# A change to a kernel

A Trainium2 kernel in raw Bass. Each change is traced through the code before it is run; then its result is given, and at the end why.

## The inputs

From the reference program:

~~~python
D_MODEL = 2048
BATCH = 1
SEQ = 256
DEPTH = 1
CHUNK = 64
Q_BLOCK = 128
D_PLE = 256
EPS = 1e-6
POOL_WIDTH = D_MODEL // 2
POOL_WINDOWS = (2, 4, 8, 16)
POOL_GROUPS = len(POOL_WINDOWS)
POOL_GROUP_WIDTH = POOL_WIDTH // POOL_GROUPS
V_HEAD = 128
MLA_HEADS = (D_MODEL // 2) // V_HEAD
MLA_WIDTH = MLA_HEADS * V_HEAD
QK_NOPE = 128
QK_ROPE = 64
QK_HEAD = QK_NOPE + QK_ROPE
Q_LORA = 512
KV_LORA = 512
ROPE_THETA = 10000.0
MIX_WIDTH = POOL_WIDTH + MLA_WIDTH
IN_COLS = POOL_WIDTH + Q_LORA + KV_LORA + QK_ROPE
PEER_HEADS = 8
PEER_NKEYS = 128
PEER_EXPERTS = PEER_NKEYS * PEER_NKEYS
PEER_DKEY = 256
PEER_HALF = PEER_DKEY // 2
PEER_TOPK = 16
PEER_TOK_BLOCK = 128
N_ATT_HEADS = 8
HEAD_DIM = 128
ATT_WIDTH = N_ATT_HEADS * HEAD_DIM
MOBA_BLOCK = 256
MOBA_TOPK = 3
Q_CHUNK = 128
N_SGU_GROUPS = 8
SGU_GROUP_DIM = 128
SGU_WIDTH = N_SGU_GROUPS * SGU_GROUP_DIM
SGU_CHUNK = 128
IN_WIDTH = 4 * ATT_WIDTH + 3 * SGU_WIDTH + 2 * D_MODEL
NEG_INF = -1e30
def setup_inputs(seed=0):
    out = dict(first_inputs(seed))
    for name, value in second_inputs(seed + 1).items():
        if name != "x":
            out[name + "_2"] = value
    return out
def setup_inputs(seed=0):
    import zlib
    import numpy as np
    out = dict(_drawn_inputs(seed))
    spreads = {}
    factors = {'mix_norm_gain': 3.028,
     'q_lat_gain': 8.0,
     'kv_lat_gain': 6.671,
     'q_norm_gain': 8.0,
     'k_norm_gain': 7.377,
     'ple_norm_gain': 193.078,
     'norm_g_2': 8.0,
     'q_norm_g_2': 34.932,
     'k_norm_g_2': 90.876,
     'sgu_norm_g_2': 24.292,
     'b_spatial_2': 9.861,
     'ffn_norm_gain': 4.114}
    for name, (base, spread) in spreads.items():
        noise = np.random.default_rng([zlib.crc32(name.encode()), seed]).standard_normal(out[name].shape)
        drawn = base * np.exp(spread * noise) if base else spread * noise
        out[name] = __import__('jax').numpy.asarray(drawn.astype(out[name].dtype))
    for name, factor in factors.items():
        out[name] = (out[name] * factor).astype(out[name].dtype)
    return out
~~~

## The kernel

This version passes the check below. Parts that the changes do not touch are left out, as marked.

~~~python
from contextlib import ExitStack
import numpy as np
import concourse.bass as bass
from concourse import mybir
F32, F32R = mybir.dt.float32, mybir.dt.float32r
I32, U32 = mybir.dt.int32, mybir.dt.uint32
ALU, ACT = mybir.AluOpType, mybir.ActivationFunctionType
AX = mybir.AxisListType.X
S = 256
NT = 2
D = 2048
DK = 16
EPS = 1e-6
POOL_W, POOL_WINDOWS = 1024, (2, 4, 8, 16)
NH, QN, QR, LORA = 8, 128, 64, 512
# ... lines 16 to 19 left out
CW = 2048
NC = 512
RAW = 4
# ... lines 23 to 38 stand in the diff
KEYS = 41
C_IN, C_ROPE, C_POOL, C_UQ, C_UKV, C_OUT, C_KEYS, C_PQ, C_PROJ, C_GATE, C_IN2, C_MERGE, C_OUT2, CHUNKS = (
# ... lines 41 to 46 stand in the diff
               ("b_spatial", 8), ("q_nope", 1), ("k_nope", 1)):
# ... lines 48 to 57 left out
SIGNALS = (
    "hi_done", "lo_done", "used", "evac0", "evac1", "consts",
    "turned", "turned_hi", "turned_lo", "squared", "mean_ok", "root_ok", "rstd_ok", "angle_ok", "sin_ok",
    "lat_T", "lat_hi", "lat_lo", "lat_sq", "lat_mean", "lat_root",
    "pool_mm", "pool_hi", "pool_lo", "ypool_mm", "ypool_hi", "ypool_lo",
# ... lines 63 to 69 stand in the diff
    "pv2_mm", "pv2_out", "att_T", "att_hi", "att_lo", "ws_ok",
    "gelu_ok", "sgu_sq", "sgu_ok", "silu_b", "sgu_mm", "sgu_out", "sgu_gated", "sgu_T", "sgu_hi", "sgu_lo",
    "merged_ok", "v_step",
    "load_x", "load_cols", "load_rows", "load_pos", "load_pool_op", "load_p", "load_ffn", "load_ws", "load_out",
)
def build(nc, x, cols, rows, positions, ffn_gain, pool_op, p_t, w_spatial_t, weights, expert_u, expert_v, out):
    with ExitStack() as ctx:
        def sb(name, shape, dt=F32):
            return ctx.enter_context(nc.sbuf_tensor(name, shape, dt))
        def placed():
            return -(-nc.sbuf_base // 32) * 32
        def over(name, base, at, shape, dt=F32R):
            return nc.alloc_sbuf_tensor_at(name, [128] + shape, dt, offset=base + 4 * at)
# ... lines 83 to 89 stand in the diff
        xT_at = placed()
        xT = sb("xT", [128, 2, DK * S], F32R)
        h = sb("h", [128, NT, D])
        W_at = placed()
        W = sb("W", [128, 20736])
        colv = sb("colv", [128, N_COLS])
        rowv = sb("rowv", [128, N_ROWS])
        ident = sb("ident", [128, 128])
# ... lines 98 to 101 left out
        st = sb("st", [128, 96])
        idx = sb("idx", [128, NT, 128], I32)
        gate = sb("gate", [128, NT, 128])
        act = sb("act", [128, NT, 128])
        ps = ctx.enter_context(nc.psum_tensor("ps", [128, 8, 512], F32))
        def w(at, *shape):
            n = int(np.prod(shape))
            v = W[:, at:at + n]
            if len(shape) == 2:
                v = v.rearrange("p (a b) -> p a b", a=shape[0])
            elif len(shape) == 3:
                v = v.rearrange("p (a b c) -> p a b c", a=shape[0], b=shape[1])
            return v
        def row(name, n):
            return rowv[:, ROWS[name]:ROWS[name] + n]
        def heads(ap, n):
            return ap.rearrange("p (h d) -> p h d", h=n)
        def per_head(ap, n, d):
            return ap.unsqueeze(2).broadcast_to([128, n, d])
        def per_dim(ap, n, d):
            return ap.unsqueeze(1).broadcast_to([128, n, d])
        def two(ap, g):
            return ap[:, 2 * g:2 * g + 2, :].rearrange("p k s -> p (k s)")
# ... lines 125 to 137 left out
        KH, KL = over("KH", W_at, 16384, [CW]), over("KL", W_at, 18432, [CW])
        xn = w(0, NT, D)
# ... lines 140 to 155 stand in the diff
        wsT = W[:, 18432:18432 + AW]
        q2T, k2T = W[:, 14336:16384], W[:, 16384:18432]
# ... lines 158 to 165 left out
        def split_into(c):
            return (KH[:, :], KL[:, :]) if c == C_KEYS else (whi[:, c % SPL, :], wlo[:, c % SPL, :])
        def banks_of(b):
            return 2 * (b % 2)
        def evac_of(b):
            return sem[f"evac{b % 2}"], b // 2 + 1
        class Topk:
            def __init__(self, nh, at):
# ... lines 174 to 185 left out
                self.part_f = [piece(16) for _ in range(2)]
                self.e_f = [piece(16) for _ in range(2)]
                self.best_u, self.top_u = best_u.bitcast(U32), top_u.bitcast(U32)
# ... lines 189 to 201 stand in the diff
            g.affine_select(out=ident[:, :], in_=tmp[:, 0:128], compare_op=ALU.is_equal, fill=0.0, base=0,
# ... lines 203 to 207 left out
                            pattern=[[-1, 128]], channel_multiplier=1).then_inc(sem["consts"], 1)
# ... lines 209 to 238 stand in the diff
        def tensor_program(pe):
            def matmul3(o, a, b, start, stop):
# ... lines 241 to 247 stand in the diff
                pe.wait_ge(sem["lo_done"], c + 1)
                hi, lo = whi[:, c % SPL, :], wlo[:, c % SPL, :]
                nk = 4 if cols_n == NC else DK
                for k in range(nk):
                    for t in range(NT):
# ... lines 253 to 259 stand in the diff
                for qn in range(n_q):
                    block_step(b, c + qn, qn, n_q, **kw)
            def turn(bank, src, g, signal):
                for k in range(2):
                    for t in range(NT):
                        m = pe.transpose(ps[:, bank, (2 * k + t) * 128:(2 * k + t + 1) * 128], src(t, 2 * g + k), ident[:, :])
                m.then_inc(signal, 1)
            def h_of(t, k):
                return h[:, t, k * 128:(k + 1) * 128]
            def entry(e, part, src=h_of):
                for g in (2 * part, 2 * part + 1):
                    if g >= 4:
                        pe.wait_ge(sem["turned_lo"], 8 * e + g - 3)
                    turn(4 + g % 4, src, g, sem["turned"])
# ... lines 274 to 292 left out
            pe.wait_ge(sem["squared"], 2)
# ... lines 294 to 308 left out
            pe.wait_ge(sem["lo_done"], C_POOL + 1)
# ... lines 310 to 321 left out
            pe.transpose(ps[:, 4, 0:128], ident[:, :], ident[:, :]).then_inc(sem["used"], 1)
# ... lines 323 to 383 left out
            for n in range(4):
                block_step(B_OUT + n, C_OUT + 8 + 2 * n, 0, 2, q0=8)
                if n:
                    pe.wait_ge(evac_of(B_OUT + n - 1)[0], evac_of(B_OUT + n - 1)[1])
                    entry(E_FFN, n - 1)
                block_step(B_OUT + n, C_OUT + 9 + 2 * n, 1, 2, q0=8)
            pe.wait_ge(sem["lo_done"], C_KEYS + 1)
            pe.wait_ge(sem["turned_lo"], 8 * E_FFN + 5)
            pe.transpose(ps[:, 4, 0:128], ident[:, :], ident[:, :]).then_inc(sem["used"], 1)
            def query_step(i):
                if i == 0:
                    entry_ready(E_FFN, 0)
                if i < 3:
# ... lines 397 to 435 stand in the diff
                    b = B_PROJ + 2 * c + n
                    pe.wait_ge(evac_of(b - 2)[0], evac_of(b - 2)[1])
                    for t in range(NT):
                        for k in range(2):
                            cs = slice((n * 2 + k) * NC, (n * 2 + k + 1) * NC)
# ... lines 441 to 462 stand in the diff
            entry(E_PLE, 1)
            for n in range(4):
                for qn in range(4):
# ... lines 466 to 470 left out
                    if n == 3 and qn in (1, 2, 3):
                        if qn == 1:
                            pe.wait_ge(sem["squared"], 6)
# ... lines 474 to 597 left out
        def scalar_program(a):
# ... lines 599 to 608 stand in the diff
                    bank = ps[:, 4 + g % 4, :]
                    a.wait_ge(sem["turned"], 8 * e + g + 1)
                    if GAINS[e] is None:
                        a.activation(two(xh, g), bank, ACT.Copy).then_inc(sem["turned_hi"], 1)
# ... lines 613 to 617 left out
            def square_rows(e, t):
                if t == 0:
                    a.wait_ge(sem["turned_lo"], 8 * e + 8)
                if t:
                    a.wait_ge(sem["squared"], 2 * e + 1)
                a.activation(junk, h[:, t, :], ACT.Square, accum_out=st[:, RSTD + t:RSTD + t + 1]).then_inc(sem["squared"], 1)
# ... lines 624 to 649 left out
            a.wait_ge(sem["used"], C_ROPE + 1)
# ... lines 651 to 701 left out
            a.wait_ge(sem["used"], C_OUT)
            for (dst, g, gain), n in zip(puts, (2, 4, 6, 8, 10, 12)):
                a.wait_ge(sem["head_T"], n)
                s = 1.0 if gain is None else colv[:, gain:gain + 1]
                a.activation(dst[:, g * 512:(g + 1) * 512], ps[:, 4 + g % 4, :], ACT.Copy, scale=s).then_inc(sem["head_put_a"], 1)
# ... lines 707 to 715 left out
            for k in range(0, NH, 2):
                a.wait_ge(sem["prob_T"], k + 1)
                a.activation(pT[:, k, :], ps[:, 4 + k % 4, 0:384], ACT.Copy).then_inc(sem["prob_put_a"], 1)
            a.wait_ge(sem["used"], C_UKV + 4)
            for g in range(NH // 2):
                a.wait_ge(sem["pv_mm"], g + 1)
                a.activation(two(xh[:, 8:16, :], g), ps[:, 6 + g % 2, :], ACT.Copy).then_inc(sem["pv_hi"], 1)
            for n in range(4):
                split(34 + 2 * n)
                if n:
# ... lines 726 to 732 stand in the diff
                if i == 1:
                    entry(E_FFN, 3, C_KEYS + 1)
                    square_rows(E_FFN, 0)
                if i == 2:
                    square_rows(E_FFN, 1)
# ... lines 738 to 812 stand in the diff
                a.wait_ge(sem["used"], last + 1)
# ... lines 814 to 817 left out
                m.then_inc(evac_of(b)[0], 1)
# ... lines 819 to 923 left out
            for n in range(4):
# ... lines 925 to 930 left out
                a.wait_ge(*evac_of(B_OUT2 + n))
                for t in range(NT):
                    a.dma_start(out[t * 128:(t + 1) * 128, n * NC:(n + 1) * NC], h[:, t, n * NC:(n + 1) * NC]).then_inc(sem["load_out"], 16)
            a.wait_ge(sem["load_out"], 16 * 4 * NT)
        def vector_program(v):
            steps = [0]
            def own(ins):
                ins.then_inc(sem["v_step"], 1)
                steps[0] += 1
                return steps[0]
            def settled(n=None):
                v.wait_ge(sem["v_step"], n or steps[0])
# ... lines 943 to 949 stand in the diff
                    v.wait_ge(sem["turned_hi"], 8 * e + g + 1)
                    if GAINS[e] is None:
                        v.tensor_tensor(two(xl, g), bank, two(xh, g).bitcast(F32), ALU.subtract).then_inc(sem["turned_lo"], 1)
# ... lines 953 to 958 left out
            def row_rstd(e):
                ss = st[:, RSTD:RSTD + NT]
                v.wait_ge(sem["squared"], 2 * e + 2)
                v.tensor_scalar(ss, ss, 1.0 / D, EPS, ALU.mult, ALU.add).then_inc(sem["mean_ok"], 1)
                v.wait_ge(sem["root_ok"], e + 1)
                v.reciprocal(ss, ss).then_inc(sem["rstd_ok"], 1)
                v.wait_ge(sem["rstd_ok"], e + 1)
            def scaled_out(b, c, dst, scale, cols_n=NC):
                v.wait_ge(sem["used"], c + 1)
                for t in range(NT):
                    m = v.tensor_scalar(dst(t), ps[:, banks_of(b) + t, 0:cols_n], st[:, scale + t:scale + t + 1], None, ALU.mult)
                m.then_inc(evac_of(b)[0], 1)
            def residual_in(b, c, at):
                v.wait_ge(sem["used"], c + 1)
# ... lines 973 to 975 left out
            def angles():
# ... lines 977 to 980 left out
                ang, turns = tmp[:, 256:320].rearrange("p (t f) -> p t f", t=NT), tmp[:, 320:384].rearrange("p (t f) -> p t f", t=NT)
# ... lines 982 to 1135 left out
            for t in range(NT):
# ... lines 1137 to 1140 left out
                v.tensor_tensor(prob[t], prob[t], per_head(sums, NH, (t + 1) * 128), ALU.mult).then_inc(sem["prob_ok"], 1)
# ... lines 1142 to 1144 left out
            for g in range(NH // 2):
                v.wait_ge(sem["pv_hi"], g + 1)
                v.tensor_tensor(two(xl[:, 8:16, :], g), ps[:, 6 + g % 2, :], two(xh[:, 8:16, :], g).bitcast(F32),
                                ALU.subtract).then_inc(sem["pv_lo"], 1)
# ... lines 1149 to 1155 left out
            def query_step(i):
                split(43 + i)
                if i == 1:
                    entry(E_FFN, 3)
                if i == 3:
                    row_rstd(E_FFN)
# ... lines 1162 to 1168 stand in the diff
            v.wait_ge(sem["load_ffn"], 16)
# ... lines 1170 to 1177 stand in the diff
                        lambda s_, o, i: v.max_index(i[:, 0:8], o[:, 0:8], s_),
# ... lines 1179 to 1190 left out
            def best_experts(tk, best, best_f, idx_out, gate_out, between, signal):
# ... lines 1192 to 1205 left out
                for j in range(2):
# ... lines 1207 to 1214 left out
                    own(v.tensor_reduce(tk.e_f[j].rearrange("p h a -> p (h a)"), cand.rearrange("p h a b -> p (h a) b"), AX, ALU.add))
                settled()
                own(v.scalar_tensor_tensor(tk.e_f[0], tk.e_f[0], float(NKEYS), tk.e_f[1], ALU.mult, ALU.add))
# ... lines 1218 to 1254 stand in the diff
            best1_fv = best1_f.rearrange("p (n a b) -> p n a b", n=NH, a=2)
            def keys_later(n):
                best_keys(one_head, s1[:, n * 256:(n + 1) * 256].rearrange("p (h a b) -> p h a b", h=1, a=2),
                          best1v[:, n:n + 1], best1_fv[:, n:n + 1], nothing)
# ... lines 1259 to 1331 stand in the diff
                peer_in(1, 0, b)
            entry(E_PLE, 0)
            entry(E_PLE, 1)
            for n in range(4):
# ... lines 1336 to 1344 left out
                cs = slice(n * NC, (n + 1) * NC)
                v.wait_ge(*evac_of(B_GATE + n))
# ... lines 1347 to 1417 left out
            def merge_step(n, i):
                c, b = C_MERGE + 12 * n + i, B_MERGE + 4 * n
                cs = slice(n * NC, (n + 1) * NC)
                split(c + 1)
                if i == 5:
                    v.wait_ge(sem["used"], c + 1)
# ... lines 1424 to 1428 left out
                    v.wait_ge(sem["used"], c + 1)
# ... lines 1430 to 1486 left out
def kernel(**inputs):
# ... lines 1488 to 1502 left out
    weights = np.concatenate([blocks_of(w_in[:, :D]), rope[None], pool, blocks_of(a["w_uq"]), blocks_of(a["w_ukv"]),
# ... lines 1504 to 1514 left out
    for g, win in enumerate(POOL_WINDOWS):
        for t in range(S):
            lo = max(0, t - win + 1)
            pool_op[lo:t + 1, g, t] = f32(1) / f32(t + 1 - lo)
            pool_op[t, g, t] -= f32(1)
    arrays = dict(
        x=a["x"][0], cols=cols, rows=rows, positions=a["positions"].reshape(NT, 128).T, ffn_gain=a["ffn_norm_gain"][None],
        pool_op=pool_op.reshape(NT, 128, 4 * S).transpose(1, 0, 2).reshape(128, NT * 4 * S),
        p_t=a["p"][0, 0].T.reshape(2, 128, S).transpose(1, 0, 2).reshape(128, 2 * S),
        w_spatial_t=a["w_spatial_2"].transpose(2, 0, 1).reshape(128, 8 * 128),
        weights=weights, expert_u=a["expert_u"], expert_v=a["expert_v"])
# ... lines 1526 to 1532 left out
~~~

## The check

Each version is built for the chip and then run in the instruction-level simulator with its race detector on. The run must end, and the outputs must be finite and agree with the reference within bounds. A version can fail by a data race, a semaphore race, a deadlock, NaN or inf, wrong values, a read of memory that it has not written, or a refusal by the build. The simulator fills memory that was never written with NaN and refuses most reads of bytes that still belong to an earlier tile.

## Change 1, to the kernel above

~~~diff
--- before.py
+++ after.py
@@ -23,16 +23,27 @@
 SPL = 2
 GR = 8
 UNITS = 16
-LAG = 2
+LAG = 1
 DIAGS = 8
 TAIL = UNITS - LAG
-ROW_ORDER = [(kind, unit, j) for p in range(UNITS) for j in range(16) for kind, unit in (("u", p + LAG), ("v", p)) if unit < UNITS]
+ROW_ORDER = ([("u", unit, j) for unit in range(LAG) for j in range(16)]
+             + [(kind, unit, j) for p in range(UNITS) for j in range(16) for kind, unit in (("u", p + LAG), ("v", p)) if unit < UNITS])
 ROW_AT = {what: n for n, what in enumerate(ROW_ORDER)}
-EARLY = 2
-SCHEDULE = (["d", "", "", "d", "", "", "", "d", "", "d", "", "s", "s"],
-            ["dr", "r", "dr", "r", "r", "dr", "r", "dr", "r", "r", "sr", "r", "s"],
-            ["dr", "r", "dr", "r", "r", "dr", "r", "dr", "r", "r", "sr", "r", "s"],
-            ["p"] + ["r"] * 12)
+FEW_ROWS = 48
+LAST_ROWS = 16
+SCHEDULE = (["d", "", "", "d", "", "", "", "d", "", "d", "", "", ""],
+            ["rw", "rs", "rd", "r", "rd", "r", "rd", "rr", "rd", "rr", "r", "rr", "r"],
+            ["rw", "rs", "r", "ro", "r", "r", "r", "rr", "r", "rr", "r", "rr", "r"],
+            ["rw", "r", "r", "ro", "r", "r", "r", "rr", "r", "rr", "r", "rr", "r"])
+def slot_of_row(n):
+    if n < FEW_ROWS:
+        return n % 4
+    if n >= len(ROW_ORDER) - LAST_ROWS:
+        return (0, 1, 4, 5, 6, 7)[n % 6]
+    return n % GR
+SLOT_OF = [slot_of_row(n) for n in range(len(ROW_ORDER))]
+ROW_ROUND = [SLOT_OF[:n + 1].count(SLOT_OF[n]) for n in range(len(ROW_ORDER))]
+ROW_BEFORE = [max((m for m in range(n) if SLOT_OF[m] == SLOT_OF[n]), default=None) for n in range(len(ROW_ORDER))]
 NEG = -1e30
 Z_W = D + QR
 RSTD = 0
@@ -41,6 +52,10 @@
     0, 16, 17, 18, 21, 25, 41, 42, 58, 60, 76, 132, 180, 196)
 B_IN, B_ROPE, B_UQ, B_UKV, B_POOL, B_OUT, B_PQ, B_PROJ, B_GATE, B_IN2, B_MERGE, B_OUT2 = (
     0, 4, 5, 8, 12, 16, 20, 24, 28, 32, 46, 62)
+TWO_RAW = range(C_PQ + 6, C_GATE + 2)
+RAW_OF = [c % 2 if c in TWO_RAW else c % RAW for c in range(CHUNKS)]
+RAW_ROUND = [RAW_OF[:c + 1].count(RAW_OF[c]) for c in range(CHUNKS)]
+RAW_BEFORE = [max((b for b in range(c) if RAW_OF[b] == RAW_OF[c]), default=None) for c in range(CHUNKS)]
 E_MIX, E_FFN, E_PLE, E_NORM2, E_MERGED = range(5)
 COLS, _at = {}, 0
 for _n, _w in (("mix", 16), ("ffn", 16), ("ple", 16), ("norm2", 16), ("pool_scale", 8), ("q_lat", 4), ("kv_lat", 4),
@@ -63,7 +78,7 @@
     "head_sq", "head_mean", "head_root", "heads_ok", "head_T", "head_put_v", "head_put_a",
     "score_mm", "score_masked", "score_max", "score_exp", "prob_ok", "prob_T", "prob_put_v", "prob_put_a",
     "pv_mm", "pv_hi", "pv_lo",
-    "proj_mm", "query_T", "query_hi", "query_lo", "query_mm", "query_out", "pT_hi", "pT_lo", "chosen", "early_used",
+    "proj_mm", "query_T", "query_hi", "query_lo", "query_mm", "query_out", "pT_hi", "pT_lo", "chosen",
     "idx1_ok", "u_used", "v_used", "tail_used", "gate_in", "gate_exp", "act_ok", "w_ok", "diag_ok", "peer_in", "emb_ok",
     "grp_sq", "grp_mean", "grp_root", "grp_ok", "silu_a", "head2_T", "head2_put_v", "head2_put_a",
     "score2_mm", "score2_masked", "score2_max", "score2_exp", "prob2_ok", "prob2_T", "prob2_put_v", "prob2_put_a",
@@ -83,7 +98,6 @@
         sem = {n: ctx.enter_context(nc.semaphore(n)) for n in SIGNALS}
         landed = [ctx.enter_context(nc.semaphore(f"landed{r}")) for r in range(RAW)]
         row_in = [ctx.enter_context(nc.semaphore(f"row_in{r}")) for r in range(GR)]
-        early_in = [ctx.enter_context(nc.semaphore(f"early_in{r}")) for r in range(2)]
         raw = sb("raw", [128, RAW, CW])
         whi = sb("whi", [128, SPL, CW], F32R)
         wlo = sb("wlo", [128, SPL, CW], F32R)
@@ -140,16 +154,15 @@
         ffn_row = W[:, 14336:14336 + D]
         qb = w(4096, NT, NC)
         qh, ql = over("qh", W_at, 6144, [4, S]), over("ql", W_at, 7168, [4, S])
-        s0 = [W[:, 5120:5120 + NC], W[:, 8192:8192 + NC]]
+        s0 = [W[:, 5120:5120 + NC], W[:, 5632:5632 + NC]]
         s1 = W[:, 12288:12288 + D]
-        pTs = w(10752, 2, S)
-        pTh, pTl = over("pTh", W_at, 11264, [2, S]), over("pTl", W_at, 11776, [2, S])
+        pTs = w(6144, 2, S)
+        pTh, pTl = over("pTh", W_at, 6656, [2, S]), over("pTl", W_at, 7168, [2, S])
         proj = w(16384, NT, D)
-        early = [W[:, 8704:8704 + D], ffn_row]
         xT_rows = over("xT_rows", xT_at, 0, [4, D], F32)
-        slots = [xT_rows[:, r, :] for r in range(4)] + [W[:, 4096 + r * D:4096 + (r + 1) * D] for r in range(4)]
-        diag = w(14848, DIAGS, 128)
-        best1, best1_f = W[:, 14336:14592], W[:, 14592:14848]
+        slots = [W[:, 8192:8192 + D], W[:, 10240:10240 + D], raw[:, 2, :], raw[:, 3, :]] + [xT_rows[:, r, :] for r in range(4)]
+        diag = w(14336, DIAGS, 128)
+        best1, best1_f = W[:, 15360:15616], W[:, 15616:15872]
         junk = ps[:, 4:8, :].rearrange("p a b -> p (a b)")
         sg = tmp[:, :].rearrange("p (t n) -> p t n", t=NT)
         B = w(0, NT, 7 * AW)
@@ -189,13 +202,26 @@
         two_heads = Topk(2, 0)
         one_head = Topk(1, 256)
         s_now = tmp[:, 0:256]
+        def rows_used(eng, n):
+            kind, unit, j = ROW_ORDER[n]
+            if kind == "u":
+                eng.wait_ge(sem["u_used"], 16 * unit + j + 1)
+            else:
+                eng.wait_ge(sem["v_used"], 16 * unit + j + 1)
+                if unit >= TAIL:
+                    eng.wait_ge(sem["tail_used"], 16 * (unit - TAIL) + j + 1)
+        def row_landed(eng, n):
+            eng.wait_ge(row_in[SLOT_OF[n]], 16 * ROW_ROUND[n])
         def sync_program(sp):
             for t in range(NT):
                 sp.dma_start(h[:, t, :], x[t * 128:(t + 1) * 128, :]).then_inc(sem["load_x"], 16)
             for c in range(CHUNKS):
-                if c >= RAW:
-                    sp.wait_ge(sem["used"], c - RAW + 1)
-                sp.dma_start(raw[:, c % RAW, :], weights[c]).then_inc(landed[c % RAW], 16)
+                if RAW_BEFORE[c] is not None:
+                    sp.wait_ge(sem["lo_done"], RAW_BEFORE[c] + 1)
+                if c == TWO_RAW.stop:
+                    for slot in (2, 3):
+                        rows_used(sp, max(n for n in range(len(ROW_ORDER)) if SLOT_OF[n] == slot))
+                sp.dma_start(raw[:, RAW_OF[c], :], weights[c]).then_inc(landed[RAW_OF[c]], 16)
         def gpsimd_program(g):
             g.memset(tmp[:, 0:128], 1.0).then_inc(sem["consts"], 1)
             g.wait_ge(sem["consts"], 1)
@@ -209,30 +235,19 @@
             def gather(dst, table, t, c, signal):
                 g.indirect_dma_start(dst, None, table[:, :],
                                      bass.IndirectOffsetOnAxis(idx[:, t, c:c + 1], 0)).then_inc(signal, 16)
-            for r in range(EARLY * 16):
-                g.wait_ge(sem["chosen"], 1)
-                if r >= 2:
-                    g.wait_ge(sem["early_used"], r - 1)
-                gather(early[r % 2], expert_u, 0, r, early_in[r % 2])
-            g.wait_ge(sem["early_used"], EARLY * 16)
-            g.wait_ge(sem["pT_lo"], 1)
-            g.wait_ge(sem["query_out"], 8)
-            g.wait_ge(evac_of(B_PROJ + 3)[0], evac_of(B_PROJ + 3)[1])
-            g.wait_ge(evac_of(B_PROJ + 2)[0], evac_of(B_PROJ + 2)[1])
-            g.wait_ge(sem["chosen"], 4)
+            g.wait_ge(sem["lo_done"], TWO_RAW.start)
             for n, (kind, unit, j) in enumerate(ROW_ORDER):
-                if n >= GR:
-                    kind0, unit0, j0 = ROW_ORDER[n - GR]
-                    if kind0 == "u":
-                        g.wait_ge(sem["u_used"], 16 * (unit0 - LAG) + j0 + 1)
-                    else:
-                        g.wait_ge(sem["v_used"], 16 * unit0 + j0 + 1)
-                        if unit0 >= TAIL:
-                            g.wait_ge(sem["tail_used"], 16 * (unit0 - TAIL) + j0 + 1)
-                if kind == "u" and unit >= NH and j == 0:
-                    g.wait_ge(sem["idx1_ok"], unit - NH + 1)
+                if ROW_BEFORE[n] is not None:
+                    rows_used(g, ROW_BEFORE[n])
+                if n == FEW_ROWS:
+                    g.wait_ge(sem["used"], C_PROJ)
+                if kind == "u" and j == 0:
+                    if unit >= NH:
+                        g.wait_ge(sem["idx1_ok"], unit - NH + 1)
+                    elif unit % 2 == 0:
+                        g.wait_ge(sem["chosen"], unit // 2 + 1)
                 t, c = unit // NH, 16 * (unit % NH) + j
-                gather(slots[n % GR], expert_u if kind == "u" else expert_v, t, c, row_in[n % GR])
+                gather(slots[SLOT_OF[n]], expert_u if kind == "u" else expert_v, t, c, row_in[SLOT_OF[n]])
             g.wait_ge(sem["load_ws"], 16)
             g.affine_select(out=heads(wsT, 8), in_=heads(wsT, 8), compare_op=ALU.is_ge, fill=0.0, base=0,
                             pattern=[[0, 8], [1, 128]], channel_multiplier=-1).then_inc(sem["ws_ok"], 1)
@@ -241,7 +256,7 @@
                 pe.matmul(o, a[0], b[0], start=start, stop=False)
                 pe.matmul(o, a[0], b[1], start=False, stop=False)
                 return pe.matmul(o, a[1], b[0], start=False, stop=stop)
-            def block_step(b, c, qn, n_q, q0=0, cols_n=NC, lhs=None):
+            def block_step(b, c, qn, n_q, q0=0, cols_n=NC, lhs=None, bank=None):
                 lh, ll = lhs or (xh, xl)
                 if qn == 0 and b >= 2:
                     pe.wait_ge(evac_of(b - 2)[0], evac_of(b - 2)[1])
@@ -253,7 +268,7 @@
                         s = slice(t * 128, (t + 1) * 128)
                         cs = slice(k * cols_n, (k + 1) * cols_n)
                         ks = q0 + qn * 4 + k
-                        m = matmul3(ps[:, banks_of(b) + t, 0:cols_n], (lh[:, ks, s], ll[:, ks, s]), (hi[:, cs], lo[:, cs]),
+                        m = matmul3(ps[:, (banks_of(b) if bank is None else bank) + t, 0:cols_n], (lh[:, ks, s], ll[:, ks, s]), (hi[:, cs], lo[:, cs]),
                                     start=(qn == 0 and k == 0), stop=(qn == n_q - 1 and k == nk - 1))
                 m.then_inc(sem["used"], 1)
             def block(b, c, n_q, **kw):
@@ -397,39 +412,35 @@
                     entry_ready(E_FFN, i)
                 if i == 3:
                     entry_ready(E_FFN, 3)
-                block_step(B_PQ + i // 4, C_PQ + i, i % 4, 4)
+                block_step(B_PQ + i // 4, C_PQ + i, i % 4, 4, bank=0)
                 if i == 1:
                     pe.wait_ge(evac_of(B_OUT + 3)[0], evac_of(B_OUT + 3)[1])
                     entry(E_FFN, 3)
             def query_turn(n):
                 pe.wait_ge(evac_of(B_PQ + n)[0], evac_of(B_PQ + n)[1])
                 if n == 0:
-                    pe.wait_ge(sem["squared"], 4)
+                    pe.wait_ge(evac_of(B_OUT + 3)[0], evac_of(B_OUT + 3)[1])
                 else:
-                    pe.wait_ge(sem["query_lo"], 2 * n)
+                    pe.wait_ge(sem["query_out"], 2 * n)
                 for g in range(2):
-                    turn(4 + g, lambda t, k: qb[:, t, k * 128:(k + 1) * 128], g, sem["query_T"])
+                    for k in range(2):
+                        for t in range(NT):
+                            m = pe.transpose(ps[:, 2 + g, (2 * k + t) * 128:(2 * k + t + 1) * 128],
+                                             qb[:, t, (2 * g + k) * 128:(2 * g + k + 1) * 128], ident[:, :])
+                    m.then_inc(sem["query_T"], 1)
             def query_scores(n):
                 pe.wait_ge(sem["query_lo"], 2 * n + 2)
                 for t in range(NT):
-                    if n:
-                        pe.wait_ge(sem["query_out"], 2 * n - 1 + t)
                     for k in range(4):
                         s = slice(t * 128, (t + 1) * 128)
                         c = slice((4 * n + k) * 128, (4 * n + k + 1) * 128)
-                        m = matmul3(ps[:, 6 + t, k * 128:(k + 1) * 128], (qh[:, k, s], ql[:, k, s]), (KH[:, c], KL[:, c]), start=True, stop=True)
+                        m = matmul3(ps[:, 2 + t, k * 128:(k + 1) * 128], (qh[:, k, s], ql[:, k, s]), (KH[:, c], KL[:, c]), start=True, stop=True)
                     m.then_inc(sem["query_mm"], 1)
-            for i in range(4):
-                query_step(i)
-            query_turn(0)
-            query_scores(0)
-            for n in range(1, 4):
-                for i in range(4 * n, 4 * n + 4):
-                    query_step(i)
-                query_turn(n)
-                query_scores(n)
-            pe.wait_ge(sem["pT_lo"], 1)
-            for c in range(2):
+            def proj_step(c):
+                if c == 0:
+                    pe.wait_ge(sem["pT_lo"], 1)
+                    pe.wait_ge(sem["query_out"], 8)
+                    pe.wait_ge(evac_of(B_PQ + 3)[0], evac_of(B_PQ + 3)[1])
                 pe.wait_ge(sem["lo_done"], C_PROJ + c + 1)
                 hi, lo = whi[:, (C_PROJ + c) % SPL, :], wlo[:, (C_PROJ + c) % SPL, :]
                 for n in range(2):
@@ -441,22 +452,35 @@
                             m = matmul3(ps[:, banks_of(b) + t, :], (pTh[:, k, t * 128:(t + 1) * 128], pTl[:, k, t * 128:(t + 1) * 128]),
                                         (hi[:, cs], lo[:, cs]), start=(k == 0), stop=(k == 1))
                     m.then_inc(sem["proj_mm"] if n == 0 else sem["used"], 1)
-            pe.wait_ge(sem["query_out"], 8)
-            pe.wait_ge(sem["query_lo"], 8)
-            pe.wait_ge(evac_of(B_PROJ + 2)[0], evac_of(B_PROJ + 2)[1])
-            pe.wait_ge(evac_of(B_PROJ + 3)[0], evac_of(B_PROJ + 3)[1])
+            for n in range(3):
+                for i in range(4 * n, 4 * n + 4):
+                    query_step(i)
+                query_turn(n)
+                query_scores(n)
+            pe.wait_ge(sem["squared"], 4)
             for unit in range(UNITS):
                 t = unit // NH
                 banks = range(4) if unit < TAIL else range(2)
+                if unit == NH:
+                    pe.wait_ge(evac_of(B_PROJ + 2)[0], evac_of(B_PROJ + 2)[1])
+                    pe.wait_ge(evac_of(B_PROJ + 3)[0], evac_of(B_PROJ + 3)[1])
                 for j in range(16):
                     n, i = ROW_AT["v", unit, j], 16 * unit + j
                     pe.wait_ge(sem["diag_ok"], i + 1)
-                    pe.wait_ge(row_in[n % GR], 16 * (n // GR + 1))
+                    row_landed(pe, n)
                     for b in banks:
                         last = UNITS - 1 if b < 2 else TAIL - 1
-                        m = pe.matmul(ps[:, (4 if t == 0 else 0) + b, :], diag[:, i % DIAGS, :], slots[n % GR][:, b * NC:(b + 1) * NC],
+                        m = pe.matmul(ps[:, (4 if t == 0 else 0) + b, :], diag[:, i % DIAGS, :], slots[SLOT_OF[n]][:, b * NC:(b + 1) * NC],
                                       start=(unit % NH == 0 and j == 0), stop=(unit == (last if t else NH - 1) and j == 15))
                     m.then_inc(sem["v_used"], 1)
+                    if unit == 0 and j in (1, 4, 7, 10):
+                        query_step(12 + j // 3)
+                    if unit == 1 and j == 1:
+                        query_turn(3)
+                    if unit == 1 and j == 4:
+                        query_scores(3)
+                    if unit == 4 and j in (3, 9):
+                        proj_step(j // 9)
             pe.wait_ge(sem["peer_in"], 7)
             entry(E_PLE, 0)
             pe.wait_ge(sem["peer_in"], 8)
@@ -599,10 +623,10 @@
             def load(name, dst, src):
                 a.dma_start(dst, src).then_inc(sem["load_" + name], 16)
             def split(c):
-                a.wait_ge(landed[c % RAW], 16 * (c // RAW + 1))
+                a.wait_ge(landed[RAW_OF[c]], 16 * RAW_ROUND[c])
                 if c >= SPL and c != C_KEYS:
                     a.wait_ge(sem["used"], c - SPL + 1)
-                a.activation(split_into(c)[0], raw[:, c % RAW, :], ACT.Copy).then_inc(sem["hi_done"], 1)
+                a.activation(split_into(c)[0], raw[:, RAW_OF[c], :], ACT.Copy).then_inc(sem["hi_done"], 1)
             def entry(e, part, used):
                 a.wait_ge(sem["used"], used)
                 for g in (2 * part, 2 * part + 1):
@@ -726,7 +750,6 @@
                     entry(E_FFN, n - 1, C_OUT + 9 + 2 * n)
                 split(35 + 2 * n)
             load("ffn", ffn_row, ffn_gain.broadcast_to([128, D]))
-            load("p", w(10752, 2, S), p_t.rearrange("p (k s) -> p k s", k=2))
             split(42)
             def query_step(i):
                 split(43 + i)
@@ -738,75 +761,82 @@
                 if i == 3:
                     root(2, st[:, RSTD:RSTD + NT], "mean_ok", "root_ok")
                     a.wait_ge(sem["rstd_ok"], 2)
-                if i % 4 == 3:
-                    b = B_PQ + i // 4
-                    a.wait_ge(sem["used"], C_PQ + i + 1)
-                    if i > 3:
-                        a.wait_ge(sem["query_T"], 2 * (i // 4))
-                    for t in range(NT):
-                        m = a.activation(qb[:, t, :], ps[:, banks_of(b) + t, :], ACT.Copy, scale=st[:, RSTD + t:RSTD + t + 1])
-                    m.then_inc(evac_of(b)[0], 1)
+            def query_block_out(n):
+                a.wait_ge(sem["used"], C_PQ + 4 * n + 4)
+                if n:
+                    a.wait_ge(sem["query_T"], 2 * n)
+                for t in range(NT):
+                    m = a.activation(qb[:, t, :], ps[:, t, :], ACT.Copy, scale=st[:, RSTD + t:RSTD + t + 1])
+                m.then_inc(evac_of(B_PQ + n)[0], 1)
             def query_turn(n):
                 for g in range(2):
                     a.wait_ge(sem["query_T"], 2 * n + g + 1)
                     if n:
                         a.wait_ge(sem["query_mm"], 2 * n)
-                    a.activation(two(qh, g), ps[:, 4 + g, :], ACT.Copy).then_inc(sem["query_hi"], 1)
+                    a.activation(two(qh, g), ps[:, 2 + g, :], ACT.Copy).then_inc(sem["query_hi"], 1)
             def query_scores(n):
                 for t in range(NT):
                     a.wait_ge(sem["query_mm"], 2 * n + t + 1)
                     if t == 0 and n >= 2:
                         a.wait_ge(sem["chosen"], n - 1)
                     dst = s1[:, n * NC:(n + 1) * NC] if t else s0[n % 2]
-                    a.activation(dst, ps[:, 6 + t, :], ACT.Copy).then_inc(sem["query_out"], 1)
-            for i in range(4):
-                query_step(i)
-            query_turn(0)
-            query_scores(0)
-            a.wait_ge(sem["load_p"], 16)
-            a.activation(pTh[:, :, :], pTs, ACT.Copy).then_inc(sem["pT_hi"], 1)
-            for n in range(1, 4):
-                for i in range(4 * n, 4 * n + 4):
-                    query_step(i)
-                query_turn(n)
-                query_scores(n)
-            split(59)
-            for c in range(2):
+                    a.activation(dst, ps[:, 2 + t, :], ACT.Copy).then_inc(sem["query_out"], 1)
+            def gate_exps(k):
+                ap = gate[:, 0, 32 * k:32 * k + 32] if k < 4 else gate[:, 1, :]
+                a.wait_ge(sem["gate_in"], k + 1)
+                a.activation(ap, ap, ACT.Exp).then_inc(sem["gate_exp"], 1)
+            def gelu_unit(unit):
+                t, c = unit // NH, 16 * (unit % NH)
+                a.wait_ge(sem["u_used"], 16 * (unit + 1))
+                a.activation(act[:, t, c:c + 16], act[:, t, c:c + 16], ACT.Gelu_apprx_tanh).then_inc(sem["act_ok"], 1)
+            def proj_out(c):
                 for n in range(2):
                     b = B_PROJ + 2 * c + n
                     a.wait_ge(*((sem["proj_mm"], c + 1) if n == 0 else (sem["used"], C_PROJ + c + 1)))
-                    if b == B_PROJ:
-                        a.wait_ge(sem["query_mm"], 8)
                     for t in range(NT):
                         m = a.activation(proj[:, t, (2 * c + n) * NC:(2 * c + n + 1) * NC], ps[:, banks_of(b) + t, :], ACT.Copy)
                     m.then_inc(evac_of(b)[0], 1)
-            def gate_exps(t):
-                a.wait_ge(sem["gate_in"], t + 1)
-                a.activation(gate[:, t, :], gate[:, t, :], ACT.Exp).then_inc(sem["gate_exp"], 1)
-            def gelu_unit(unit):
-                t, c = unit // NH, 16 * (unit % NH)
-                if unit < LAG:
-                    a.wait_ge(sem["early_used"], 16 * (unit + 1))
-                else:
-                    a.wait_ge(sem["u_used"], 16 * (unit - LAG + 1))
-                a.activation(act[:, t, c:c + 16], act[:, t, c:c + 16], ACT.Gelu_apprx_tanh).then_inc(sem["act_ok"], 1)
-            split(60)
-            split(61)
-            gate_exps(0)
-            for unit in range(LAG):
-                gelu_unit(unit)
+            for n in range(3):
+                for i in range(4 * n, 4 * n + 4):
+                    query_step(i)
+                query_block_out(n)
+                query_turn(n)
+                query_scores(n)
+                if n == 1:
+                    gate_exps(0)
             for unit in range(UNITS):
                 t = unit // NH
+                gelu_unit(unit)
                 a.wait_ge(sem["w_ok"], unit + 1)
                 for j in range(16):
                     i, c = 16 * unit + j, 16 * (unit % NH) + j
                     if i >= DIAGS:
                         a.wait_ge(sem["v_used"], i - DIAGS + 1)
                     a.activation(diag[:, i % DIAGS, :], ident[:, :], ACT.Copy, scale=act[:, t, c:c + 1]).then_inc(sem["diag_ok"], 1)
-                    if j == 3 and LAG <= unit + 1 < UNITS:
-                        gelu_unit(unit + 1)
-                    if j == 3 and unit == 5:
-                        gate_exps(1)
+                    if unit == 0 and j in (1, 4, 7, 10):
+                        query_step(12 + j // 3)
+                    if unit == 1 and j == 3:
+                        query_turn(3)
+                    if unit == 1 and j == 6:
+                        query_scores(3)
+                    if unit in (1, 2, 3) and j == 10:
+                        gate_exps(unit)
+                    if unit == 3 and j == 0:
+                        a.wait_ge(sem["query_mm"], 8)
+                        a.wait_ge(sem["query_lo"], 8)
+                        load("p", pTs, p_t.rearrange("p (k s) -> p k s", k=2))
+                    if unit == 3 and j == 8:
+                        a.wait_ge(sem["load_p"], 16)
+                        a.activation(pTh[:, :, :], pTs, ACT.Copy).then_inc(sem["pT_hi"], 1)
+                        split(59)
+                    if unit == 4 and j in (8, 14):
+                        proj_out(j // 14)
+                    if unit == 5 and j in (2, 8):
+                        split(60 + j // 8)
+                    if unit == 7 and j == 4:
+                        gate_exps(4)
+                if unit == 0:
+                    query_block_out(3)
             entry(E_PLE, 0, C_GATE)
             entry(E_PLE, 1, C_GATE)
             def sigmoids(b, last, sg_free, n):
@@ -943,7 +973,7 @@
             def split(c):
                 hi, lo = split_into(c)
                 v.wait_ge(sem["hi_done"], c + 1)
-                v.tensor_tensor(lo, raw[:, c % RAW, :], hi.bitcast(F32), ALU.subtract).then_inc(sem["lo_done"], 1)
+                v.tensor_tensor(lo, raw[:, RAW_OF[c], :], hi.bitcast(F32), ALU.subtract).then_inc(sem["lo_done"], 1)
             def entry(e, part):
                 for g in (2 * part, 2 * part + 1):
                     bank = ps[:, 4 + g % 4, :]
@@ -1162,7 +1192,7 @@
             def query_turn(n):
                 for g in range(2):
                     v.wait_ge(sem["query_hi"], 2 * n + g + 1)
-                    v.tensor_tensor(two(ql, g), ps[:, 4 + g, :], two(qh, g).bitcast(F32), ALU.subtract).then_inc(sem["query_lo"], 1)
+                    v.tensor_tensor(two(ql, g), ps[:, 2 + g, :], two(qh, g).bitcast(F32), ALU.subtract).then_inc(sem["query_lo"], 1)
             for i in range(4):
                 query_step(i)
             query_turn(0)
@@ -1170,8 +1200,6 @@
             v.wait_ge(*evac_of(B_OUT + 3))
             for t in range(NT):
                 own(v.scalar_tensor_tensor(xn[:, t, :], h[:, t, :], st[:, RSTD + t:RSTD + t + 1], ffn_row, ALU.mult, ALU.mult))
-            v.wait_ge(sem["pT_hi"], 1)
-            v.tensor_tensor(pTl[:, :, :], pTs, pTh[:, :, :].bitcast(F32), ALU.subtract).then_inc(sem["pT_lo"], 1)
             def top16(sets, between):
                 last = [steps[0]] * len(sets)
                 todo = [lambda s_, o, i: v.max(o[:, 0:8], s_),
@@ -1218,37 +1246,69 @@
                 settled()
                 v.tensor_copy(idx_out, tk.e_f[0]).then_inc(signal, 1)
                 own(v.tensor_copy(gate_out, tk.top.rearrange("p h a -> p (h a)")))
-            def early_dots():
-                for r in range(EARLY * 16):
-                    slot = early[r % 2]
-                    v.wait_ge(early_in[r % 2], 16 * (r // 2 + 1))
-                    v.tensor_tensor_reduce(slot, slot, xn[:, 0, :], 1.0, 0.0, ALU.mult, ALU.add, act[:, 0, r:r + 1]).then_inc(sem["early_used"], 1)
-                    yield
+            def gates_in(t, cs):
+                n = (cs.stop - cs.start) // 16
+                g3 = heads(gate[:, t, cs], n)
+                settled()
+                own(v.tensor_copy(st[:, 72:72 + n].unsqueeze(2), g3[:, :, 0:1]))
+                settled()
+                v.tensor_tensor(g3, g3, per_head(st[:, 72:72 + n], n, 16), ALU.subtract).then_inc(sem["gate_in"], 1)
+            def gates_out(t, cs, k):
+                n = (cs.stop - cs.start) // 16
+                g3 = heads(gate[:, t, cs], n)
+                v.wait_ge(sem["gate_exp"], k + 1)
+                own(v.tensor_reduce(st[:, 56:56 + n], g3, AX, ALU.add))
+                settled()
+                own(v.reciprocal(st[:, 56:56 + n], st[:, 56:56 + n]))
+                settled()
+                own(v.tensor_tensor(g3, g3, per_head(st[:, 56:56 + n], n, 16), ALU.mult))
+                settled()
+            def unit_weights(unit):
+                t, cs = unit // NH, slice(16 * (unit % NH), 16 * (unit % NH) + 16)
+                v.wait_ge(sem["act_ok"], unit + 1)
+                v.tensor_tensor(act[:, t, cs], act[:, t, cs], gate[:, t, cs], ALU.mult).then_inc(sem["w_ok"], 1)
+            def dot(unit, j):
+                t, n, c = unit // NH, ROW_AT["u", unit, j], 16 * (unit % NH) + j
+                row_landed(v, n)
+                slot = slots[SLOT_OF[n]]
+                v.tensor_tensor_reduce(slot, slot, xn[:, t, :], 1.0, 0.0, ALU.mult, ALU.add, act[:, t, c:c + 1]).then_inc(sem["u_used"], 1)
+            def peer_in(t, bank, b):
+                cs = slice(b * NC, (b + 1) * NC)
+                v.tensor_tensor(h[:, t, cs], ps[:, bank + b, :], h[:, t, cs], ALU.add).then_inc(sem["peer_in"], 1)
+            def pair_cols(n):
+                return slice(32 * n, 32 * n + 32)
             def at_step(n):
                 todo = iter(SCHEDULE[n])
-                query = iter(range(4 * n + 4, 4 * n + 8))
-                turns = [n + 1]
+                chunks = iter(range(4, 8) if n == 0 else range(12, 16))
+                rows_ = iter(range(16))
                 def go():
                     for what in next(todo):
                         if what == "d":
-                            query_step(next(query))
+                            query_step(next(chunks))
                         elif what == "s":
-                            if turns:
-                                query_turn(turns.pop())
-                        elif what == "p":
-                            split(C_PROJ + 1)
+                            query_turn(n + 1)
+                        elif what == "w":
+                            unit_weights(n - 1)
+                        elif what == "o":
+                            gates_out(0, pair_cols(n - 1), n - 1)
                         else:
-                            next(early_row, None)
+                            dot(n, next(rows_))
                 return go
-            early_row = early_dots()
             for n in range(4):
                 hd, go = 2 * n, at_step(n)
                 v.wait_ge(sem["query_out"], 2 * n + 1)
                 best_keys(two_heads, s0[n % 2].rearrange("p (h a b) -> p h a b", h=2, a=2), two_heads.best, two_heads.best_f, go)
                 best_experts(two_heads, two_heads.best, two_heads.best_f, idx[:, 0, hd * 16:(hd + 2) * 16].rearrange("p (h a) -> p h a", h=2),
                              gate[:, 0, hd * 16:(hd + 2) * 16], go, sem["chosen"])
-            for _ in early_row:
-                pass
+                gates_in(0, pair_cols(n))
+                if n == 0:
+                    query_turn(1)
+                    for j in range(16):
+                        dot(0, j)
+                        if j == 1:
+                            gates_out(0, pair_cols(0), 0)
+                        if j in (2, 5, 8, 11):
+                            query_step(8 + j // 3)
             def nothing():
                 pass
             best1v = best1.rearrange("p (n a b) -> p n a b", n=NH, a=2)
@@ -1259,73 +1319,48 @@
             def experts_later(n):
                 best_experts(one_head, best1v[:, n:n + 1], best1_fv[:, n:n + 1], idx[:, 1, n * 16:(n + 1) * 16].unsqueeze(1),
                              gate[:, 1, n * 16:(n + 1) * 16], nothing, sem["idx1_ok"])
-            def gates_in(t):
-                g3 = heads(gate[:, t, :], NH)
-                settled()
-                own(v.tensor_copy(st[:, 72:80].unsqueeze(2), g3[:, :, 0:1]))
-                settled()
-                v.tensor_tensor(g3, g3, per_head(st[:, 72:80], NH, 16), ALU.subtract).then_inc(sem["gate_in"], 1)
-            def gates_out(t):
-                g3 = heads(gate[:, t, :], NH)
-                v.wait_ge(sem["gate_exp"], t + 1)
-                own(v.tensor_reduce(st[:, 56:64], g3, AX, ALU.add))
-                settled()
-                own(v.reciprocal(st[:, 56:64], st[:, 56:64]))
-                settled()
-                own(v.tensor_tensor(g3, g3, per_head(st[:, 56:64], NH, 16), ALU.mult))
-                settled()
-            def unit_weights(unit):
-                t, cs = unit // NH, slice(16 * (unit % NH), 16 * (unit % NH) + 16)
-                v.wait_ge(sem["act_ok"], unit + 1)
-                v.tensor_tensor(act[:, t, cs], act[:, t, cs], gate[:, t, cs], ALU.mult).then_inc(sem["w_ok"], 1)
-            def peer_in(t, bank, b):
-                cs = slice(b * NC, (b + 1) * NC)
-                v.tensor_tensor(h[:, t, cs], ps[:, bank + b, :], h[:, t, cs], ALU.add).then_inc(sem["peer_in"], 1)
-            split(60)
-            split(61)
-            gates_in(0)
-            gates_out(0)
-            for unit in range(LAG):
-                unit_weights(unit)
             v.wait_ge(sem["query_out"], 8)
-            for p in range(TAIL):
-                unit = p + LAG
-                t = unit // NH
+            for p in range(3, TAIL):
                 for j in range(16):
-                    n, c = ROW_AT["u", unit, j], 16 * (unit % NH) + j
-                    v.wait_ge(row_in[n % GR], 16 * (n // GR + 1))
-                    v.tensor_tensor_reduce(slots[n % GR], slots[n % GR], xn[:, t, :], 1.0, 0.0, ALU.mult, ALU.add, act[:, t, c:c + 1]).then_inc(sem["u_used"], 1)
-                    if p < 4:
+                    dot(p + LAG, j)
+                    if j == 0:
+                        unit_weights(p)
+                    if p == 3 and j == 4:
+                        gates_out(0, pair_cols(3), 3)
+                    if 3 <= p < 7:
                         if j in (2, 8):
-                            keys_later(2 * p + j // 8)
+                            keys_later(2 * (p - 3) + j // 8)
                         if j in (5, 11):
-                            experts_later(2 * p + j // 11)
-                    if p == 5 and j == 0:
-                        gates_in(1)
-                    if p == 5 and j == 5:
-                        gates_out(1)
+                            experts_later(2 * (p - 3) + j // 11)
+                    if p == 3 and j == 13:
+                        v.wait_ge(sem["pT_hi"], 1)
+                        v.tensor_tensor(pTl[:, :, :], pTs, pTh[:, :, :].bitcast(F32), ALU.subtract).then_inc(sem["pT_lo"], 1)
+                        split(59)
+                    if p == 5 and j in (4, 10):
+                        split(60 + j // 10)
+                    if p == 7 and j == 1:
+                        gates_in(1, slice(0, 128))
+                    if p == 7 and j == 6:
+                        gates_out(1, slice(0, 128), 4)
                     if p == 8 and j == 4:
                         v.wait_ge(sem["v_used"], 128)
                         for b in range(4):
                             peer_in(0, 4, b)
-                    if j == 8 and p + 1 >= LAG:
-                        unit_weights(p + 1)
             v.wait_ge(sem["v_used"], 16 * TAIL)
             for b in (2, 3):
                 peer_in(1, 0, b)
             for i in range(16 * LAG):
                 unit, j = TAIL + i // 16, i % 16
                 n, c = ROW_AT["v", unit, j], 16 * (unit % NH) + j
-                if i == 8:
-                    unit_weights(UNITS - 1)
                 if j == 0:
+                    unit_weights(unit)
                     v.wait_ge(sem["w_ok"], unit + 1)
-                v.wait_ge(row_in[n % GR], 16 * (n // GR + 1))
+                row_landed(v, n)
                 if i:
                     v.wait_ge(sem["tail_used"], i)
                 else:
                     v.wait_ge(sem["peer_in"], 6)
-                v.scalar_tensor_tensor(h[:, 1, D // 2:], slots[n % GR][:, D // 2:], act[:, 1, c:c + 1], h[:, 1, D // 2:],
+                v.scalar_tensor_tensor(h[:, 1, D // 2:], slots[SLOT_OF[n]][:, D // 2:], act[:, 1, c:c + 1], h[:, 1, D // 2:],
                                        ALU.mult, ALU.add).then_inc(sem["tail_used"], 1)
             v.wait_ge(sem["v_used"], 16 * UNITS)
             for b in (0, 1):
~~~

### Trace

1. The diff, hunk by hunk.
- Constants: `LAG` goes 2 to 1 and `TAIL` to 15. `ROW_ORDER` gains a unit-0 prefix, `SCHEDULE` is new, and `SLOT_OF`, `ROW_ROUND` and `ROW_BEFORE` are added.
- `TWO_RAW` = chunks 48..61 on raw slots 0 and 1, with `RAW_OF`, `RAW_ROUND`, `RAW_BEFORE`.
- `early_used`, `early_in` and the early buffers go.
- The W map moves: second `s0`, `pTs/pTh/pTl`, `diag`, `best1`. `slots` become W 8192..12287, raw 2 and 3, and four xT rows.
- Sync: raw reuse waits on `lo_done`. GpSimd: gathers start after `lo_done` 48.
- PE: query blocks use banks 0 and 1, turns and scores use 2 and 3. Query block 3 and the projection move inside the unit loop.
- Scalar: the same moves, with `gelu_unit` at the head of each unit, and `gate_exps` in five parts.
- Vector: `at_step` now issues dots, weights, gates and turns. `query_turn(1)` and unit 0's dots follow step n=0.

2. Row order. u0_j is n=j. For p<15, u(p+1)_j is 16+32p+2j and v(p)_j is 17+32p+2j; v15_j is 496+j. That totals 512. Rows 0..47 use slots 0..3, 48..495 use n%8, and 496..511 avoid slots 2 and 3. Each reuse calls `rows_used(g, ROW_BEFORE[n])`, and `row_landed` uses the per-slot round, so counts stay exact: row 4 reuses slot 0 after `u_used` 1, and its landing wait is 32.

3. Raw slots 2 and 3. Do gathers overwrite chunks? Chunk 46 is in slot 2 and 47 in slot 3. `g.wait_ge(sem["lo_done"], TWO_RAW.start)` is 48, so both have been read by Vector, and by Scalar through `hi_done`. Chunks 48..61 use slots 0 and 1. Chunk 62 returns to slot 2 after rows 490 (u15_13, `u_used` 254) and 491 (v14_13, `v_used` 238). These are the last users of slots 2 and 3. Closed.

4. Raw slots 0 and 1. Chunk 48 waits for `lo_done` 45 (chunk 44), chunk 49 for 46, chunk 60 for 59, chunk 64 for 61. The Trainium skill's DMA page warns about two DMAs in flight on one semaphore; here each slot's previous load has been consumed before the next is issued. Closed.

5. W map: xn 0..4095, qb 4096..5119, s0 5120..6143, qh 6144..7167, ql 7168..8191, slots 8192..12287, s1 12288..14335, ffn_row 14336..16383. pTs, pTh and pTl cover 6144..7679; the load of p waits for `query_mm` 8 and `query_lo` 8. diag covers ffn_row, whose reader (the xn instruction) precedes `w_ok` 1 on Vector. No clash. xT rows are first gathered at n=48, after `used` 58, when chunk 57 has been multiplied.

6. PSUM. Query blocks all use banks 0 and 1. Is block 1 able to overwrite block 0? PE `query_turn(0)` waits for `evac_of(B_PQ)` before block 1 starts. Banks 2 and 3: turn 0 waits for the evacuation of B_OUT+3, turn n waits for `query_out` 2n, and scores n wait for `query_lo` 2n+2. Single users at each point, so the early part is ordered.

7. Progress through block 0. PE runs query steps 0..3, turn 0, scores 0. Scalar runs the matching steps to `query_out` 2. Vector has run steps 0..3 and `query_turn(0)`, giving `query_lo` 2. It waits for `query_out` 1 and runs n=0 with `SCHEDULE[0]`. Its four "d" entries are `query_step(4..7)`, the last being split(50).

8. Progress through block 1. Scalar `query_turn(1)` waits for `query_T` 3, 4 and `query_mm` 2. Vector runs `gates_in(0, ...)`, then `query_turn(1)`, giving `query_lo` 4. PE scores 1 give `query_mm` 4, and Scalar gives `query_out` 4, then `gate_exps(0)`. Does `gates_out` in Vector's j==1 hang? It waits for `gate_exp` 1, and Scalar needs only `query_lo` 4 and `gate_in` 1, both given earlier. It passes.

9. Progress through chunks 50..53. Vector's unit-0 loop calls `query_step(8 + j // 3)` at j = 2, 5, 8, 11, which is splits 51..54. Rows 0..15 arrive since `lo_done` reached 48 in n=0 and `chosen` is 1. PE steps 8..11 use chunks 50..53, so `used` reaches 54. Scalar `query_block_out(2)` waits for 54 and passes. PE turn 2 waits for `query_out` 4 and passes, giving `query_T` 6. Scalar `query_turn(2)` waits for `query_T` 5, 6 and `query_mm` 4, and gives `query_hi` 6.

10. Block 2's scores. PE waits `pe.wait_ge(sem["query_lo"], 2 * n + 2)` = 6. `query_lo` is incremented only in Vector's `query_turn`: turns 0 and 1 give 4. Which call gives 6? `SCHEDULE[0]` has no "s"; the explicit call after n=0 is `query_turn(1)`. Turn 2 is the "s" of n=1 (`query_turn(n + 1)`), in the second entry `"rs"`.

11. What precedes that "s" on Vector? Entry 0 of `SCHEDULE[1]` is `"rw"`: `dot(1, 0)`, then `unit_weights(0)`, which does `v.wait_ge(sem["act_ok"], unit + 1)` = 1. `dot(1, 0)` is row 16, slot 0, whose previous row 12 has been used, so it passes. `act_ok` is incremented only in Scalar's `gelu_unit`.

12. Where does Scalar issue `gelu_unit(0)`? At the head of `for unit in range(UNITS)`, after the whole `for n in range(3)` loop. The end of that loop is `query_scores(2)`, whose t=0 wait is `a.wait_ge(sem["query_mm"], 2 * n + t + 1)` = 5. `query_mm` stands at 4 until PE scores 2 run.

13. Could an unseen call break the ring? The bodies of `top16` and `best_experts` are partly left out, but `go` takes entries in order, so however it is called, "w" of n=1 precedes "s" of n=1. The ring is: Vector at `act_ok` 1, Scalar at `query_mm` 5, PE at `query_lo` 6. Engine streams run in program order, and the overview page of the Trainium skill gives each engine its own stream joined only by semaphores. No timing avoids it.

14. Is the same pattern present at n=2? There "rw" waits for `act_ok` 2, and turn 3 belongs to unit 1 on Scalar (j == 3), after `gelu_unit(1)`. That order agrees; only turn 2 sits on the wrong side. GpSimd stalls too, once rows 17 onward need `v_used` or `u_used`.

15. Weighing. The accesses before the stall (raw slots, W map, banks 0 to 3) are ordered by the waits in steps 3 to 6, and nothing printed suggests a build refusal. The three-engine ring is certain on every schedule, and it is met before any output is written. The forecast is a hang at Vector's `unit_weights(0)`, Scalar's `query_scores(2)` and PE's `query_scores(2)`.

Verdict before the run: it deadlocks (chance of passing: 4 in 100).

### Result

The version deadlocked.

~~~text
DeadlockException: Deadlock detected!
simulate(): machine quiescent with 52 timeline(s) still parked — deadlock:
  core 0 I-10250: parked on SemWait { wait: SyncWait { sync_type: semaphore, id: 149, ant_name: Some("query_mm"), wait_mode: sem_ge_imm, wait_value: Some(5), wait_reg: None }, receive_overhead_ns: 4 }
  core 0 I-12112: parked on SemWait { wait: SyncWait { sync_type: semaphore, id: 160, ant_name: Some("act_ok"), wait_mode: sem_ge_imm, wait_value: Some(1), wait_reg: None }, receive_overhead_ns: 7 }
  core 0 I-175: parked on SemWait { wait: SyncWait { sync_type: semaphore, id: 101, ant_name: Some("lo_done"), wait_mode: sem_ge_imm, wait_value: Some(56), wait_reg: None }, receive_overhead_ns: 0 }
[cut]
~~~

## Trying a fix

Steps 10 to 13 found it: `query_mm` 5 is Scalar's wait and `act_ok` 1 Vector's. `lo_done` 56 is likely Sync's, for chunk 57; the rest is cut. Turn 2 must precede `unit_weights(0)`. Swapping two entries supplies that; `SCHEDULE[2]` needs "w" first and stays.

~~~diff
--- before.py
+++ after.py
@@ -33,5 +33,5 @@
 LAST_ROWS = 16
 SCHEDULE = (["d", "", "", "d", "", "", "", "d", "", "d", "", "", ""],
-            ["rw", "rs", "rd", "r", "rd", "r", "rd", "rr", "rd", "rr", "r", "rr", "r"],
+            ["rs", "rw", "rd", "r", "rd", "r", "rd", "rr", "rd", "rr", "r", "rr", "r"],
             ["rw", "rs", "r", "ro", "r", "r", "r", "rr", "r", "rr", "r", "rr", "r"],
             ["rw", "r", "r", "ro", "r", "r", "r", "rr", "r", "rr", "r", "rr", "r"])
~~~

Turn 2 gives `query_lo` 6, PE scores 2 follow, and Scalar reaches `gelu_unit(0)`. Two dots now precede `w_ok` 1; rows 16 and 18 need no `v_used`, since row 21 is the first that does. Split 55 still follows the weights, the list keeps 13 entries and 16 dots, and the later waits recount without a ring. What remains is a race or value fault the hang hid, perhaps in left-out lines. Chance of passing: 82 in 100.

The patched version passed the check.

The printed part of the first run's message does not show PE's wait for `query_lo` 6; that side of the ring is read from the code. The pass confirms that this three-engine wait is gone and that no later fault which the check sees was hidden behind it; the patched version was not run on a chip. Swapping the entries cures the cycle. `unit_weights(0)` now follows `dot(1, 1)` and turn 2 as well as `dot(1, 0)`, and every dot, split and wait is kept. An explicit `query_turn(2)` after unit 0's dots, with "s" taken from n=1, should also serve.

## Why change 1 failed

The deciding fact is in the code: when streams each run in order, and each waits for an increment that stands behind the next one's wait, no schedule ends. The Trainium skill's overview page, with its separate instruction streams joined only by semaphores, makes it a hang on a chip too (not run). Before the change, `gelu_unit` and `unit_weights` stood after all four query rounds on Scalar and Vector, so no query turn waited behind a weight.

The trace in hindsight. The forecast was right, and steps 10 to 13 reached the real ring.

Step 14 is false in "once rows 17 onward need `v_used` or `u_used`" as the point of the GpSimd stall. Row 17 needs `u_used` 14, and row 20 needs 17, which `dot(1, 0)` supplies. The first blocked gather is row 21, whose slot 1 waits for row 17 and so for `v_used` 1.

Step 5 is false in "xT rows are first gathered at n=48". The wait for `used` 58 stands at n=48, but rows 48 to 51 use slots 0 to 3, and the first xT slot is slot 4, at row 52. The ordering it concludes still holds.

Step 13 dealt with left-out callers soundly, since `next(todo)` fixes the order. The first run settled that the stall is reached; the pass of the patched version bears out the accesses closed in steps 3 to 6, as far as the check sees them. Step 14's finding on n=2 also held, since `SCHEDULE[2]` passed unchanged.

To carry over. When work is moved or interleaved in an engine's stream, list for each new or moved wait, and for each wait whose increment moved, where that increment stands in the producer's stream. Then check that nothing ahead of it needs, directly or through other engines, something that the waiting engine issues only after the wait.
